# A change to a kernel

A Trainium2 kernel in raw Bass. Each change is traced through the code before it is run; then its result is given, and at the end why.

## The inputs

From the reference program:

~~~python
D_MODEL = 1024
BATCH = 1
SEQ = 256
DEPTH = 2
N_MIXERS = 4
N_MEM = 256
EPS = 1e-6
NEG = -1e30
D_FF = ((8 * D_MODEL // 3 + 255) // 256) * 256
POOL_WINDOWS = (2, 4, 8, 16)
POOL_GROUP = D_MODEL // len(POOL_WINDOWS)
NSA_HEADS = 16
NSA_KV_HEADS = 4
NSA_HEAD_DIM = D_MODEL // NSA_HEADS
NSA_CMP_BLOCK = 32
NSA_CMP_STRIDE = 16
NSA_SEL_BLOCK = 64
NSA_N_SELECT = 16
NSA_WINDOW = 512
NSA_CMP_HIDDEN = 4 * NSA_HEAD_DIM
NSA_Q_BLOCK = 64
NSA_KV_WIDTH = NSA_KV_HEADS * NSA_HEAD_DIM
NSA_FORCE = 1e4
NSA_IN_WIDTH = D_MODEL + 6 * NSA_KV_WIDTH + 3 * NSA_HEADS
GLA_HEADS = 4
GLA_DK = D_MODEL // 2 // GLA_HEADS
GLA_DV = D_MODEL // GLA_HEADS
GLA_GATE_RANK = 16
GLA_TAU = 16.0
GLA_CHUNK = 64
GLA_IN_WIDTH = 2 * GLA_HEADS * GLA_DK + 2 * GLA_HEADS * GLA_DV + GLA_GATE_RANK
CONV_WIDTH = 31
XATTN_HEADS = 4
XATTN_HEAD_DIM = D_MODEL // XATTN_HEADS
F32 = jnp.float32
DEPTH_2 = 1
HEAD_DIM = 64
DIFF_HEADS = 4
DIFF_V_DIM = 2 * HEAD_DIM
DSA_HEADS = 4
DSA_LATENT = 128
def setup_inputs(seed=0):
    out = dict(first_inputs(seed))
    for name, value in second_inputs(seed + 1).items():
        if name != "x":
            out[name + "_2"] = value
    return out
def setup_inputs(seed=0):
    import zlib
    import numpy as np
    out = dict(_drawn_inputs(seed))
    spreads = {}
    factors = {'ffn1_norm': 3.989,
     'mix_norm': 3.039,
     'xattn_norm': 8.0,
     'mem_norm': 8.0,
     'ffn2_norm': 5.268,
     'pool_b': 2.711,
     'norm_mix_2': 4.531,
     'gate_b_2': 8.0,
     'diff_lambda_2': 6.101,
     'diff_subln_2': 8.0,
     'dsa_kv_norm_2': 8.0,
     'norm_mlp_2': 3.582}
    for name, (base, spread) in spreads.items():
        noise = np.random.default_rng([zlib.crc32(name.encode()), seed]).standard_normal(out[name].shape)
        drawn = base * np.exp(spread * noise) if base else spread * noise
        out[name] = __import__('jax').numpy.asarray(drawn.astype(out[name].dtype))
    for name, factor in factors.items():
        out[name] = (out[name] * factor).astype(out[name].dtype)
    return out
~~~

## The kernel

This version passes the check below. Parts that the changes do not touch are left out, as marked.

~~~python
import math
from contextlib import ExitStack
import numpy as np
import concourse.bass as bass
from concourse import mybir
F32 = mybir.dt.float32
F32R = mybir.dt.float32r
ALU = mybir.AluOpType
ACT = mybir.ActivationFunctionType
AX = mybir.AxisListType.X
P = 128
D = 1024
S = 256
T = S // P
# ... lines 15 to 23 left out
N_CMP, CMP_BLOCK, CMP_STRIDE, CMP_HID = 15, 32, 16, 256
COLS = dict(aq=0, ak=512, av=1024, bq=1536, bkv=2048, biq=2176, bik=2432, biw=2464,
            cq=2472, ck=2728, cv=2984, g=3240)
N_BUCKETS, MAX_DISTANCE = 32, 128
TOPK = 64
LAM_INIT = 0.8 - 0.6 * math.exp(-0.3 * 0)
POOL_WINDOWS = (2, 4, 8, 16)
C_IDENT, C_FLIP, C_CAUSAL, C_CMP, C_VIS = 0, 128, 256, 512, 544
C_HOT, C_BAND, C_END = 546, 930, 930 + 4 * 384
def constant_table():
    c = np.zeros((P, C_END), np.float32)
    i = np.arange(P)
    c[i, C_IDENT + i] = 1.0
    c[i, C_FLIP + 127 - i] = 1.0
    q, k = i[:, None], i[None, :]
    c[:, C_CAUSAL + 128:C_CAUSAL + 256] = np.where(k <= q, 0.0, NEG)
    n = np.arange(N_CMP)
    for t in range(T):
        end = n * CMP_STRIDE + CMP_BLOCK - 1
        c[:, C_CMP + 16 * t:C_CMP + 16 * t + N_CMP] = np.where(end[None, :] <= 128 * t + q, 0.0, NEG)
    c[:, C_VIS] = i >= CMP_BLOCK - 1
    dist = 255 - np.arange(384)
    half = N_BUCKETS // 2
    nf = np.maximum(dist, 1).astype(np.float32)
    large = half + (np.log(nf / np.float32(half)) / np.float32(math.log(MAX_DISTANCE / half))
                    * np.float32(N_BUCKETS - half)).astype(np.int32)
    bucket = np.where(dist < half, dist, np.minimum(large, N_BUCKETS - 1))
    bucket = np.where(dist < 0, N_BUCKETS, bucket)
    c[bucket, C_HOT + np.arange(384)] = 1.0
    for w, win in enumerate(POOL_WINDOWS):
        for tile, to in ((0, np.arange(S)), (1, np.arange(P, S))):
            frm = tile * P + i
            gap = to[None, :] - frm[:, None]
            cnt = np.minimum(to + 1, win).astype(np.float32)
            m = np.where((gap >= 0) & (gap < win), np.float32(1) / cnt[None, :], 0) - (gap == 0)
            at = C_BAND + 384 * w + 256 * tile
            c[:, at:at + len(to)] = m
    return c
class Uses:
    def __init__(self):
        self.n = [0] * SLOTS
    def next(self, slot):
        self.n[slot] += 1
        return self.n[slot]
class Count:
    def __init__(self):
        self.n = 0
    def next(self, k=1):
        self.n += k
        return self.n
def build(nc, A, out, upto=None):
    ds = bass.ds
    with ExitStack() as ctx:
        def sb(name, shape, dt=F32):
            return ctx.enter_context(nc.sbuf_tensor(name, shape, dt))
        def sem(name):
            return ctx.enter_context(nc.semaphore(name))
        raw = sb("raw", [P, SLOTS, SLAB])
        whi = sb("whi", [P, SLOTS, SLAB], F32R)
        wlo = sb("wlo", [P, SLOTS, SLAB], F32R)
        x = sb("x", [P, T, D])
        xn = sb("xn", [P, T, D])
        aT_hi = sb("aT_hi", [P, KD, S], F32R)
        aT_lo = sb("aT_lo", [P, KD, S], F32R)
        hs = sb("hs", [P, T, 512])
        hT_hi = sb("hT_hi", [P, 4, S], F32R)
        hT_lo = sb("hT_lo", [P, 4, S], F32R)
        gain = sb("gain", [P, 2, D])
        cst = sb("cst", [P, C_HOT])
        area = sb("area", [P, 14000])
        zero = sb("zero", [P, 512], F32R)
        small = sb("small", [P, 64])
        ps = ctx.enter_context(nc.psum_tensor("ps", [P, 8, 512], F32))
        ident = cst[:, C_IDENT:C_IDENT + 128]
        ssq, var, rstd = small[:, 0:2], small[:, 2:4], small[:, 4:6]
        minus_half = small[:, 6:8]
        nmx, den, rec = small[:, 8:14], small[:, 14:20], small[:, 20:26]
        landed = [sem(f"landed{s}") for s in range(SLOTS)]
        hi_ready = [sem(f"hi_ready{s}") for s in range(SLOTS)]
        lo_ready = [sem(f"lo_ready{s}") for s in range(SLOTS)]
# ... lines 104 to 110 stand in the diff
        pool_step, act_step, dve_step = sem("pool_step"), sem("act_step"), sem("dve_step")
        act_evac, dve_evac = sem("act_evac"), sem("dve_evac")
        gate_half, silu_made, hid_made = sem("gate_half"), sem("silu_made"), sem("hid_made")
        hid_turned, hT_hi_made, hT_made = sem("hid_turned"), sem("hT_hi_made"), sem("hT_made")
        scored, maxed, exped, weighed = sem("scored"), sem("maxed"), sem("exped"), sem("weighed")
        probs_turned, probs_kept, pv_done = sem("probs_turned"), sem("probs_kept"), sem("pv_done")
        o_hi, o_kept = sem("o_hi"), sem("o_kept")
        cmp_scored, cmp_centred, cmp_exped, cmp_weighed = (sem(f"cmp_{n}") for n in ("scored", "centred", "exped", "weighed"))
        cmp_turned, cmp_kept = sem("cmp_turned"), sem("cmp_kept")
        cmp_hid_turned, cmp_hid_kept = sem("cmp_hid_turned"), sem("cmp_hid_kept")
        pos_in, w2_in, gelu_made, cmp_made = (sem(n) for n in ("pos_in", "w2_in", "gelu_made", "cmp_made"))
        cond_in, cond_made = sem("cond_in"), sem("cond_made")
        ada_landed, ada_used, ada_out = ([sem(f"{n}{b}") for b in range(2)] for n in ("ada_landed", "ada_used", "ada_out"))
        ada_in, ada_summed, ones_made = sem("ada_in"), sem("ada_summed"), sem("ones_made")
        hot_in, dist_made, dist_out, skew_in = (sem(n) for n in ("hot_in", "dist_made", "dist_out", "skew_in"))
        lam_summed, row_in, gate_b_in, bias_turned = (sem(n) for n in ("lam_summed", "row_in", "gate_b_in", "bias_turned"))
        summed, powered, index_scored, lat_kept = (sem(n) for n in ("summed", "powered", "index_scored", "lat_kept"))
        branch_done, branch_kept, mask_row = sem("branch_done"), sem("branch_kept"), sem("mask_row")
        stored, relu_made, index_read = sem("stored"), sem("relu_made"), sem("index_read")
        kT = area[:, 0:2048].rearrange("p (k s) -> p k s", k=KD)
        vm = area[:, 2048:4096].rearrange("p (t d) -> p t d", t=T)
        qT = area[:, 4096:6144].rearrange("p (k s) -> p k s", k=KD)
        PT = area[:, 6144:8192]
        pool_b = area[:, 6144:7168]
        pool_s = area[:, 7168:8192]
        band = area[:, 8192:8192 + 4 * 384].rearrange("p (w c) -> p w c", w=4)
        xnf = xn[:, :, :].rearrange("p t n -> p (t n)")
        hsf = hs[:, :, :].rearrange("p t n -> p (t n)")
        Pb = [xnf[:, 512 * b:512 * b + 512] for b in range(3)]
        ksT = area[:, 6144:7168].rearrange("p (g s) -> p g s", g=4)
        kwT = area[:, 7168:8192].rearrange("p (g s) -> p g s", g=4)
        vs = area[:, 8192:8704].rearrange("p (t n) -> p t n", t=T)
        vw = area[:, 8704:9216].rearrange("p (t n) -> p t n", t=T)
        gates = area[:, 9216:9312].rearrange("p (t n) -> p t n", t=T)
        blk = area[:, 9344:11264].rearrange("p (v j g n) -> p v j g n", v=2, j=16, g=4)
        nsaP = [area[:, 9344 + 2048 * b:11392 + 2048 * b].rearrange("p (r n) -> p r n", r=4) for b in range(2)]
        nsaPc = [a.rearrange("p (r n) -> p r n", r=4) for a in (area[:, 13440:13952], hsf[:, 512:1024])]
        cmpP = hsf[:, 0:512].rearrange("p (t h n) -> p t h n", t=T, h=NSA_H)[:, :, :, 0:N_CMP]
        cmp_max, cmp_rec = (xnf[:, c:c + 32].rearrange("p (t h) -> p t h", t=T) for c in (1888, 1920))
        pos_rows, posT = hsf[0:32, 0:128], hsf[:, 128:160]
        hidT = hsf[:, 160:400].rearrange("p (v h n) -> p v h n", v=2, h=2)
        cmp_pieces = ((0, 900 + P), (900 + P, 1920 - 900 - P))
        hid_rows = [xnf[0:4 * N_CMP, 256 * v:256 * v + 256] for v in range(2)]
        w2k = hsf[:, 400:656].rearrange("p (h n) -> p h n", h=2)
        w2v = hsf[:, 656:784].rearrange("p (h n) -> p h n", h=2)
        kcT = xnf[:, 1568:1628]
        vcmp = xnf[0:15, 1628:1884]
        aTf_hi = aT_hi[:, :, :].rearrange("p k s -> p (k s)")
        aTf_lo = aT_lo[:, :, :].rearrange("p k s -> p (k s)")
        yT = area[:, 0:2048].rearrange("p (k s) -> p k s", k=KD)
        yTf = area[:, 0:2048]
        mod = area[:, 0:3072]
        out_gate = area[:, 2048:3072]
        bgate = area[:, 3072:9216].rearrange("p (t n) -> p t n", t=T)
        aqT = area[:, 9216:10240].rearrange("p (k s) -> p k s", k=4)
        akT = area[:, 10240:11264].rearrange("p (k s) -> p k s", k=4)
        av = area[:, 11264:12288].rearrange("p (t n) -> p t n", t=T)
        bqT = area[:, 9216:10240].rearrange("p (k s) -> p k s", k=4)
        kvn = area[:, 10240:10496].rearrange("p (t n) -> p t n", t=T)
        iqT = area[:, 10496:11008].rearrange("p (k s) -> p k s", k=2)
        ikT = area[:, 11008:11264]
        cqT = area[:, 11264:11776].rearrange("p (k s) -> p k s", k=2)
        ckT = area[:, 11776:12288].rearrange("p (k s) -> p k s", k=2)
        cv = area[:, 12288:12800].rearrange("p (t n) -> p t n", t=T)
        iw = area[:, 12800:12816].rearrange("p (t n) -> p t n", t=T)
        bias = area[:, 12816:13840].rearrange("p (h k) -> p h k", h=4)
        kvT = area[:, 1536:1792]
        w_uv = area[:, 1792:2048].rearrange("p (h e) -> p h e", h=4)
        oA = hsf.rearrange("p (t h e) -> p t h e", t=T, h=4)
        PTd = hsf.rearrange("p (h m q) -> p h m q", h=4, m=2)
        skew = gain[:, 1, :].rearrange("p (h k) -> p h k", h=4)
        PTu = [xnf[:, 1056 + 256 * b:1312 + 256 * b] for b in range(2)]
        o_lat, score_part = xnf[:, 1056:1568], xnf[:, 1568:1824]
        sel = [yT[:, 4:5 + t, P * t:P * t + P] for t in range(T)]
        index_bank = (2, 3, 6, 7)
        work = [xnf[:, 1056:1184], xnf[:, 1184:1440]]
        top8 = [xnf[:, 1824:1832], xnf[:, 1960:1968]]
        subln, kv_gain = xnf[:, 1568:1696], xnf[:, 1832:1960]
        condT = area[:, 13952:13960]
        ada_turns = [(range(0, 2), 1), (range(2, 10), 1), (range(10, 12), 0)]
# ... lines 191 to 213 left out
        def program(e):
            for l in L:
                e.norm(5 * l, mem=True)
# ... lines 217 to 264 left out
        def _(sp):
            uses = Uses()
            stages = Count()
            def slab(slot, halves, n=None):
                if n is None:
                    n = uses.next(slot)
                if not (type(n) is int and n == 1):
                    sp.wait_ge(lo_ready[slot], n - 1)
                for dst, src in halves:
                    sp.dma_start(dst, src).then_inc(landed[slot], 16)
# ... lines 275 to 285 left out
            def ada_slabs(turn):
                w = A["ada_w_2"][0].rearrange("(k p) n -> p k n", p=P)
                for c in ada_turns[turn][0]:
                    for s in range(2):
                        if c == ada_turns[turn][0][0]:
                            sp.wait_ge(lo_ready[2 + s], uses.n[2 + s])
                        else:
                            sp.wait_ge(ada_used[s], c)
                        d = raw[:, 2 + s, :].rearrange("p (k n) -> p k n", k=4)
                        for j in range(2):
                            sp.dma_start(d[:, 2 * j:2 * j + 2, :], w[:, 4 * s + 2 * j:4 * s + 2 * j + 2, 512 * c:512 * c + 512])\
# ... lines 297 to 300 left out
            class Sp:
                def norm(self, m, mem=False, turn=True, keep=False, modulate=False):
                    stages.next()
                def kv(self, l):
                    stages.next()
                    for c in range(4):
                        chunk(A["xattn_w_kv"][l], 512 * c, 512, 2 * (c % 2))
                        if l == 0 and c < T:
                            sp.dma_start(x[:, c, :], A["x"][0, c * P:(c + 1) * P, :]).then_inc(x_in, 16)
                def ffn(self, w_in, w_out):
# ... lines 311 to 325 left out
                    with sp.Fori(1, rounds) as i:
# ... lines 327 to 345 left out
                def project(self, w, gated=False):
                    stages.next()
                    if not gated:
                        for s in range(2):
                            sp.wait_ge(ada_used[s], ada_seen[s])
# ... lines 351 to 355 left out
                    for c in range(2):
                        chunk(w, 512 * c, 512, 2 * c)
                    for c, c0 in enumerate((1024, 1280, 1536, 2048)):
                        chunk(w, c0, 256, 2 * (c % 2))
                    wv = w.rearrange("(k p) n -> p k n", p=P)
                    for s in range(2):
                        d = raw[:, s, :].rearrange("p (k h n) -> p k h n", k=4, h=2)
                        slab(s, [(d[:, :, h, :], wv[:, 4 * s:4 * s + 4, c0:c0 + 256]) for h, c0 in enumerate((1792, 2304))])
                    chunk(w, 2560, 48, 2)
                def nsa_compress(self):
                    stages.next()
                    for v in range(2):
                        w = A["nsa_cmp_w1"][0, v].rearrange("(j p) n -> p j n", p=P)
                        for s in range(2):
                            d = raw[:, 2 * v + s, :].rearrange("p (j n) -> p j n", j=8)
                            slab(2 * v + s, [(d[:, 4 * j:4 * j + 4, :], w[:, 8 * s + 4 * j:8 * s + 4 * j + 4, :])
                                             for j in range(2)])
                def nsa_attend(self):
                    stages.next()
                    chunk(A["nsa_w_o"][0], 0, 512, 0)
                    ada_slabs(1)
                def skip(self, *_):
                    stages.next()
                ada = diff_bias = diff = latent = dsa = skip
                def moba(self):
                    stages.next(2)
                def wide_inputs(self):
                    stages.next()
                    w = A["w_in_2"][0]
                    chunk(w, COLS["g"], 512, 0)
                    pieces(w, [(0, COLS["biq"], 256)] + [(256 + 32 * j, COLS["bik"], 32) for j in range(4)]
                           + [(384, COLS["biw"], 8)], 392, 2)
                    for c in range(1, 6):
                        chunk(w, COLS["g"] + 512 * c, 512, 2 * ((c + 1) % 2))
                    for c, n in enumerate(("aq", "ak", "av"), 7):
                        chunk(w, COLS[n], 512, 2 * (c % 2))
                def sparse_inputs(self):
                    stages.next(2)
                    w = A["w_in_2"][0]
                    chunk(w, COLS["bq"], 512, 0)
                    pieces(w, [(0, COLS["bkv"], P), (P, COLS["cv"], 256)], 384, 2)
                    chunk(w, COLS["cq"], 512, 0)
                def merge(self):
                    stages.next()
                    a = A["w_br_a_2"][0].rearrange("(k p) n -> p k n", p=P)
                    for s in range(2):
                        d = raw[:, s, :].rearrange("p (k n) -> p k n", k=4)
                        slab(s, [(d[:, 2 * j:2 * j + 2, :], a[:, 2 * j:2 * j + 2, 512 * s:512 * s + 512]) for j in range(2)])
                    for s, n in ((2, "w_br_b_2"), (3, "w_br_c_2")):
                        w = A[n][0].rearrange("(k p) n -> p k n", p=P)
                        d = raw[:, s, :].rearrange("p (k n) -> p k n", k=2)
                        slab(s, [(d[:, j:j + 1, :], w[:, j:j + 1, :]) for j in range(2)])
                def mlp(self):
                    stages.next()
                    rounds = 8
                    wi = A["w_ff1_2"][0].rearrange("(k p) n -> p k n", p=P)
                    wo = A["w_ff2_2"][0].rearrange("(k p) n -> p k n", p=P)
                    base = list(uses.n)
                    def up(i):
                        for s in range(2):
                            d = raw[:, s, :].rearrange("p (k n) -> p k n", k=4)
                            slab(s, [(d[:, 2 * j:2 * j + 2, :], wi[:, 4 * s + 2 * j:4 * s + 2 * j + 2, ds(512 * i, 512)])
                                     for j in range(2)], base[s] + i + 1)
                    def down(i, first=2):
                        for s in range(2):
                            d = raw[:, first + s, :].rearrange("p (k n) -> p k n", k=2)
                            slab(first + s, [(d[:, j:j + 1, :], wo[:, ds(4 * i + 2 * s + j, 1), :]) for j in range(2)],
                                 base[2 + s] + i + 1 if first == 2 else None)
                    up(0)
                    with sp.Fori(1, rounds) as i:
                        up(i)
                        down(i - 1)
                    for s in range(4):
                        uses.n[s] += rounds - s // 2
                    down(rounds - 1, 0)
                def end(self):
                    sp.wait_ge(stage_act, stages.n)
                    sp.wait_ge(stage_dve, stages.n)
                def cut(self):
                    if upto != "mix_0":
# ... lines 436 to 441 stand in the diff
                sp.dma_start(out[0, t * P:(t + 1) * P, :], x[:, t, :]).then_inc(stored, 16)
            sp.wait_ge(stored, 16 * T)
        @block.gpsimd
        def _(pool):
            stages, steps = Count(), Count()
            squares = Count()
            def enter():
                if stages.n:
                    pool.wait_ge(stage_act, stages.n)
                    pool.wait_ge(stage_dve, stages.n)
                stages.next()
            def load_gain(m):
                pool.dma_start(gain[:, m % 2, :], gains[m].unsqueeze(0).to_broadcast([P, D])).then_inc(gain_in[m % 2], 16)
            def power(src, dst, n, mean):
                pool.tensor_scalar(var8[:, 0:n], src, 1.0 / mean, EPS, ALU.mult, ALU.add).then_inc(pool_step, 1)
                pool.wait_ge(pool_step, steps.next())
                return pool.tensor_tensor(dst, var8[:, 0:n], minus_half8[:, 0:n], ALU.pow)
            def spread(to, row, done):
                pool.dma_start(to, row.unsqueeze(0).to_broadcast([P, row.shape[0]])).then_inc(done, 16)
            def load_skew(b):
                pool.dma_start(skew, bass.AP(dist_dram.tensor, 4 * 384 * b, [[1, P], [384, 4], [1, S]])).then_inc(skew_in, 16)
            def store_ada(turn):
                cs, buf = ada_turns[turn]
                for c in cs:
                    pool.wait_ge(ada_used[1], c + 1)
                    pool.dma_start(ada_dram[c], ada_acc(c, buf)).then_inc(ada_out[c % 2], 16)
                for b in range(2):
# ... lines 469 to 475 stand in the diff
                    for t in range(T):
                        pool.wait_ge(squared, squares.next())
                        power(ssq[:, t:t + 1], rstd[:, t:t + 1], 1, D).then_inc(rstd_made, 1)
                        pool.wait_ge(rstd_made, 2 * m + t + 1)
                    if m + 1 < len(gains):
                        load_gain(m + 1)
                    self.norms = m + 1
                    if m == 9:
                        self.load_ada(0)
                        pool.dma_start(hot, A["constants"][0:33, C_HOT:C_HOT + 384]).then_inc(hot_in, 16)
                        pool.dma_start(rel[0:32], A["rel_bias_2"]).then_inc(hot_in, 16)
                        pool.memset(rel[32:33], NEG).then_inc(mask_row, 1)
                        pool.wait_ge(mask_row, 1)
                        spread(lam_in, A["diff_lambda_2"][0].rearrange("a d -> (a d)"), hot_in)
                def kv(self, l):
                    enter()
                    if l == 0:
                        pool.dma_start(condT, A["c_2"].rearrange("a (k p) -> p (a k)", p=P), allow_slow_non_contiguous=True)\
                            .then_inc(cond_in, 16)
                def ffn(self, w_in, w_out):
                    enter()
                    if self.norms == 2:
                        pool.dma_start(pool_b, A["pool_b"][0].unsqueeze(0).to_broadcast([P, D])).then_inc(mix_in, 16)
                        pool.dma_start(pool_s, A["pool_scale"][0].unsqueeze(0).to_broadcast([P, D])).then_inc(mix_in, 16)
                        pool.dma_start(area[:, 8192:8192 + 4 * 384], A["constants"][:, C_BAND:C_END]).then_inc(mix_in, 16)
                    if self.norms == 5:
                        load_mem()
                def pool(self):
                    enter()
                def query(self, l):
                    enter()
                def cross(self, l):
                    enter()
                    store_ada(2 * l)
                def project(self, w, gated=False):
                    enter()
                    if gated:
                        self.load_ada(1)
                def load_ada(self, part):
                    pool.dma_start(ada_parts, ada_dram[6 * part:6 * part + 6].rearrange("c p n -> p c n")).then_inc(ada_in, 16)
                    spread(ada_bias, A["ada_b_2"][0][3072 * part:3072 * part + 3072], ada_in)
                def nsa_inputs(self):
                    enter()
                    pool.dma_start(pos_rows, A["nsa_cmp_pos"][0].rearrange("v (j a) d -> (v j) (a d)", a=2))\
                        .then_inc(pos_in, 16)
                    for to, v in ((w2k[:, :, 0:64], 0), (w2k[:, :, 64:128], 0), (w2v, 1)):
                        pool.dma_start(to, A["nsa_cmp_w2"][0, v].rearrange("(h p) n -> p h n", p=P)).then_inc(w2_in, 16)
                def nsa_compress(self):
                    enter()
                def nsa_attend(self):
                    enter()
                    store_ada(1)
                def ada(self, part):
                    enter()
                    pool.memset(ones, 1.0).then_inc(ones_made, 1)
                    pool.wait_ge(ones_made, part + 1)
                    if part == 0:
                        pool.wait_ge(dist_made, 2)
                        pool.dma_start(dist_dram, dist_rows).then_inc(dist_out, 16)
                def wide_inputs(self):
                    enter()
                    for t in range(T):
                        spread(bgate[:, t, :], A["gate_b_2"][0], gate_b_in)
                    pool.wait_ge(dist_out, 16)
                    load_skew(0)
                    spread(subln, A["diff_subln_2"][0], row_in)
                def diff_bias(self):
                    enter()
                def diff(self):
                    enter()
                    load_skew(1)
                def sparse_inputs(self):
                    enter()
                    pool.wait_ge(summed, 1)
                    power(ss8, rstd8, 8, P).then_inc(powered, 1)
                    spread(kv_gain, A["dsa_kv_norm_2"][0], row_in)
                    pool.dma_start(w_uv, A["dsa_w_uv_2"][0].rearrange("h r e -> r h e")).then_inc(row_in, 16)
                    enter()
                def latent(self):
                    enter()
                    load_skew(2)
                    pool.wait_ge(summed, 3)
                    power(ss8[:, 0:2], rstd8[:, 0:2], 2, P).then_inc(powered, 1)
                def dsa(self, t):
                    enter()
                def moba(self):
                    enter()
                    enter()
                def merge(self):
                    enter()
                def mlp(self):
                    enter()
                def end(self):
# ... lines 569 to 575 stand in the diff
            pool.memset(minus_half, -0.5).then_inc(pool_step, 1)
            pool.memset(zero.bitcast(F32)[:, :], 0.0).then_inc(zero_made, 1)
            pool.wait_ge(pool_step, steps.next())
            program(Pool())
        @block.scalar
        def _(act):
            stages, steps, uses, done = Count(), Count(), Uses(), Uses()
            c_sq, c_turned, c_ffn = Count(), Count(), Count()
            units, groups = Count(), Count()
            def enter(updates_x=False):
                if stages.n:
                    act.wait_ge(stage_dve, stages.n)
                    act.wait_ge(stage_act, stages.n)
                stages.next()
                fresh[0] = updates_x
                x_updates.next(int(updates_x))
            fresh, x_updates = [False], Count()
            def leave():
                act.drain().then_inc(stage_act, 1)
            arrived = [0] * SLOTS
            def split(slot, n=None, doubled=False, transfers=2):
                if n is None:
                    n = uses.next(slot)
                if type(n) is int:
                    arrived[slot] += 16 * transfers
                    act.wait_ge(landed[slot], arrived[slot])
                else:
                    act.wait_ge(landed[slot], 32 * n + (arrived[slot] - 32 * uses.n[slot]))
                if not (type(n) is int and n == 1):
                    act.wait_ge(consumed[slot], n - 1)
                to, of = twice(slot) if doubled else (whi[:, slot, :], raw[:, slot, :])
                act.activation(to, of, ACT.Copy).then_inc(hi_ready[slot], 1)
            def chunks(count, evac, doubled=(), transfers=(), after=None):
                for c in range(count):
                    if c + 1 == count and count % 2 == 0:
                        next_slabs()
                    if c + 1 < count:
                        for s in range(2):
                            split(2 * ((c + 1) % 2) + s, doubled=c + 1 in doubled,
                                  transfers=dict(transfers).get(c + 1, 2))
                    pair = 2 * (c % 2)
                    done.next(pair)
                    act.wait_ge(consumed[pair + 1], done.next(pair + 1))
                    evac(c, 4 * (chunk_no.n % 2)).then_inc(act_evac, 1)
                    chunk_no.next()
                    if after:
                        after(c)
            chunk_no = Count()
            def next_slabs():
                for s in range(2):
                    split(s)
            def turned(banks):
                for b in range(banks):
                    act.wait_ge(rows_turned, c_turned.next())
                    t, k = b // 2, 4 * (b % 2)
                    act.activation(aT_hi[:, k:k + 4, t * P:(t + 1) * P],
                                   ps[:, b, :].rearrange("p (k n) -> p k n", k=4), ACT.Copy).then_inc(aT_hi_made, 1)
            class Act:
                def norm(self, m, mem=False, turn=True, keep=False, modulate=False):
                    early = fresh[0]
                    if early:
                        act.wait_ge(x_half, x_updates.n)
                        act.wait_ge(stage_act, stages.n)
                        stages.next()
# ... lines 640 to 651 stand in the diff
                            act.wait_ge(squared, c_sq.n)
                        junk = hs[:, :, :].rearrange("p t n -> p (t n)") if mem else xn[:, t, :]
                        act.activation(junk, src[:, t, :], ACT.Square, accum_out=ssq[:, t:t + 1])\
                           .then_inc(squared, 1)
                        c_sq.next()
                    if m == 0:
                        next_slabs()
                    if turn:
                        turned(4)
                    leave()
                def kv(self, l):
                    enter()
                    def evac(c, b):
                        if c < 2:
                            return act.activation(kT[:, 4 * c:4 * c + 2, :], ps[:, b, :], ACT.Copy)
                        return act.activation(vm[:, 0, 512 * (c - 2):512 * (c - 1)], ps[:, b, :], ACT.Copy)
                    chunks(4, evac)
                    leave()
                def ffn(self, w_in, w_out):
                    enter(updates_x=True)
                    rounds = FF // HI
                    ub, db, fb = list(uses.n), list(done.n), c_ffn.n
                    def first_half(i):
                        act.wait_ge(gate_half, fb + i + 1)
                        act.activation(hs[:, 0, 0:HI], ps[:, 4, 0:HI], ACT.Silu).then_inc(silu_made, 1)
                        act.wait_ge(consumed[1], db[1] + i + 1)
                        act.activation(hs[:, 1, 0:HI], ps[:, 5, 0:HI], ACT.Silu).then_inc(silu_made, 1)
                    def second_half(i):
                        act.wait_ge(hid_turned, fb + i + 1)
                        act.activation(hT_hi[:, 0:2, :], ps[:, 6, :], ACT.Copy).then_inc(hT_hi_made, 1)
                    with act.Fori(0, rounds - 1) as i:
                        split(0, ub[0] + i + 1)
                        first_half(i)
                        split(1, ub[1] + i + 1)
                        second_half(i)
                        split(2, ub[2] + i + 1)
                    for s in range(3):
                        uses.n[s] += rounds - 1
                        arrived[s] += 32 * (rounds - 1)
                    split(3)
                    first_half(rounds - 1)
                    second_half(rounds - 1)
                    for s in range(4):
                        done.n[s] += (rounds, rounds, rounds - 1, 1)[s]
                    next_slabs()
                    c_ffn.next(rounds)
                    leave()
                def pool(self):
                    enter(updates_x=True)
                    act.wait_ge(cond_in, 16)
                    act.activation(condT, condT, ACT.Silu).then_inc(cond_made, 1)
                    split(2)
                    for b in range(4):
                        act.wait_ge(rows_turned, c_turned.next())
                        act.activation(aT_hi[:, 2 * b:2 * b + 2, :], ps[:, b, :], ACT.Copy).then_inc(aT_hi_made, 1)
                    done.next(2)
                    leave()
                def query(self, l):
                    enter()
                    chunks(2, lambda c, b: act.activation(qT[:, 4 * c:4 * c + 2, :], ps[:, b, :], ACT.Copy,
                                                          scale=1.0 / 16))
                    leave()
                def cross(self, l):
                    enter()
                    def exps(u):
                        U = units.n + u
                        act.wait_ge(maxed, U + 1)
                        if u >= 3:
                            act.wait_ge(probs_turned, U - 2)
                        act.activation(Pb[u % 3][:, 0:S], ps[:, u % 3, 0:S], ACT.Exp, bias=nmx[:, 2 * (u % 3):2 * (u % 3) + 1],
                                       accum_out=den[:, 2 * (u % 3):2 * (u % 3) + 1]).then_inc(exped, 1)
                    def keep(u):
                        h, t = u // 2, u % 2
                        act.wait_ge(probs_turned, units.n + u + 1)
                        if h >= 2:
                            act.wait_ge(pv_done, groups.n + h - 1)
                        act.activation(PTc(h)[:, :, t * P:(t + 1) * P],
                                       ps[:, 3 + u % 2, 0:S].rearrange("p (m q) -> p m q", m=2),
                                       ACT.Copy).then_inc(probs_kept, 1)
                    def out_hi(h):
# ... lines 732 to 1009 left out
        def _(dve):
# ... lines 1011 to 1079 left out
            class Dve:
                def norm(self, m, mem=False, turn=True, keep=False, modulate=False):
                    enter()
                    dve.wait_ge(gain_in[m % 2], 16 * (m // 2 + 1))
                    src = xn if mem else x
                    to = x if keep else xn
# ... lines 1086 to 1088 left out
                    for t in range(T):
# ... lines 1090 to 1092 left out
                        if modulate:
                            step(last)
                            last = dve.tensor_tensor(xn[:, t, :], xn[:, t, :], mod[:, 0:1024], ALU.add)
# ... lines 1096 to 1149 left out
                def pool(self):
# ... lines 1151 to 1160 left out
                    for b in range(4):
                        t, c = b // 2, slice(512 * (b % 2), 512 * (b % 2) + 512)
                        step(dve.tensor_tensor(xn[:, t, c], ps[:, 4 + b, :], pool_s[:, c], ALU.mult))
                        last = dve.tensor_tensor(x[:, t, c], x[:, t, c], xn[:, t, c], ALU.add)
# ... lines 1165 to 1520 left out
                def merge(self):
# ... lines 1522 to 1529 left out
                    for br in range(3):
                        dve.wait_ge(branch_done, 4 + br)
                        for t in range(T):
                            g = bgate[:, t, 1024 * br:1024 * br + 1024].rearrange("p (c n) -> p c n", c=2)
                            y = ps[:, 4 * (br % 2) + 2 * t:4 * (br % 2) + 2 * t + 2, :]
                            m = xn[:, t, :].rearrange("p (c n) -> p c n", c=2)
# ... lines 1536 to 1540 left out
                        if br:
                            dve.wait_ge(branch_kept, 3 + br + 1)
                            for t in range(T):
                                g = bgate[:, t, 1024 * br:1024 * br + 1024]
                                last = dve.tensor_tensor(xn[:, t, :], xn[:, t, :], g, ALU.add)
# ... lines 1546 to 1549 left out
                def mlp(self):
# ... lines 1551 to 1569 left out
                    for t in range(T):
                        y = xn[:, t, :]
# ... lines 1572 to 1591 left out
        def _(pe):
# ... lines 1593 to 1632 left out
            def turn_rows(normed=None):
                for b in range(4):
# ... lines 1635 to 1637 left out
                    for k in range(4):
                        f = 4 * (b % 2) + k
                        last = pe.transpose(ps[:, b, P * k:P * k + P], xn[:, t, P * f:P * f + P], ident)
                    last.then_inc(rows_turned, 1)
            class Pe:
                def norm(self, m, mem=False, turn=True, keep=False, modulate=False):
# ... lines 1644 to 1701 left out
                def pool(self):
                    enter()
                    pe.wait_ge(mix_in, 48)
                    for b in range(4):
                        for j in range(2):
                            k = 2 * b + j
                            o = ps[:, b, S * j:S * j + S]
                            pe.matmul(o, xn[:, 0, P * k:P * k + P], band[:, k // 2, 0:S], start=True, stop=False)
                            last = pe.matmul(o[:, P:S], xn[:, 1, P * k:P * k + P], band[:, k // 2, S:S + P],
# ... lines 1711 to 2106 left out
            pe.wait_ge(const_in, 16)
            pe.wait_ge(zero_made, 1)
            program(Pe())
_NAMES = ["x", "mem", "ffn1_norm", "ffn1_w_in", "ffn1_w_out", "mix_norm", "xattn_norm", "mem_norm", "xattn_w_q",
# ... lines 2111 to 2121 left out
    A = {n: nc.dram_tensor(f"in_{n}", a.shape, F32, kind="ExternalInput").ap() for n, a in arrays.items()}
# ... lines 2123 to 2126 left out
~~~

## The check

Each version is built for the chip and then run in the instruction-level simulator with its race detector on. The run must end, and the outputs must be finite and agree with the reference within bounds. A version can fail by a data race, a semaphore race, a deadlock, NaN or inf, wrong values, a read of memory that it has not written, or a refusal by the build. The simulator fills memory that was never written with NaN and refuses most reads of bytes that still belong to an earlier tile.

## Change 1, to the kernel above

~~~diff
--- before.py
+++ after.py
@@ -104,7 +104,7 @@
         consumed = [sem(f"consumed{s}") for s in range(SLOTS)]
         stage_act, stage_dve = sem("stage_act"), sem("stage_dve")
         x_half = sem("x_half")
-        x_in, mem_in, const_in, gain_in = sem("x_in"), sem("mem_in"), sem("const_in"), [sem(f"gain_in{b}") for b in range(2)]
+        x_in, mem_in, const_in, gain_in = sem("x_in"), [sem(f"mem_in{l}") for l in range(2)], sem("const_in"), [sem(f"gain_in{b}") for b in range(2)]
         zero_made, mix_in = sem("zero_made"), sem("mix_in")
         squared, rstd_made, rows_normed = sem("squared"), sem("rstd_made"), sem("rows_normed")
         rows_turned, aT_hi_made, aT_made = sem("rows_turned"), sem("aT_hi_made"), sem("aT_made")
@@ -436,6 +436,8 @@
                         chunk(A["xattn_w_q"][0], 0, 512, 0)
                     sp.wait_ge(stage_act, stages.n)
                     sp.wait_ge(stage_dve, stages.n)
+            for t in range(T):
+                sp.dma_start(xn[:, t, :], A["mem"][0, t * P:(t + 1) * P, :]).then_inc(mem_in[0], 16)
             sp.dma_start(cst[:, :], A["constants"][:, 0:C_HOT]).then_inc(const_in, 16)
             program(Sp())
             for t in range(T):
@@ -469,7 +471,7 @@
                     pool.wait_ge(ada_out[b], 16 * (cs[-1] + 1) // 2)
             def load_mem():
                 for t in range(T):
-                    pool.dma_start(xn[:, t, :], A["mem"][0, t * P:(t + 1) * P, :]).then_inc(mem_in, 16)
+                    pool.dma_start(xn[:, t, :], A["mem"][0, t * P:(t + 1) * P, :]).then_inc(mem_in[1], 16)
             class Pool:
                 def norm(self, m, mem=False, turn=True, keep=False, modulate=False):
                     enter()
@@ -569,7 +571,6 @@
                     pass
                 def cut(self):
                     pass
-            load_mem()
             load_gain(0)
             pool.memset(minus_half8, -0.5).then_inc(pool_step, 1)
             pool.wait_ge(pool_step, steps.next())
@@ -640,12 +641,12 @@
                         fresh[0] = False
                     else:
                         enter()
-                    if mem:
-                        act.wait_ge(mem_in, 32 * (m // 5 + 1))
                     if m == 1:
                         act.wait_ge(x_in, 16 * T)
                     src = xn if mem else x
                     for t in range(T):
+                        if mem:
+                            act.wait_ge(mem_in[m // 5], 16 * (t + 1) if m == 0 else 16 * T)
                         if early and t:
                             act.wait_ge(stage_dve, stages.n - 1)
                         if mem and t:
~~~

### Trace

1. The hunks in order.
   - Names: `mem_in` changes from one semaphore to a list of two, `mem_in[0]` and `mem_in[1]`.
   - SP preamble: two new `sp.dma_start(xn[:, t, :], A["mem"]...)` for t = 0, 1, each `.then_inc(mem_in[0], 16)`, placed before the `cst` load and `program(Sp())`.
   - `load_mem` on the gpsimd queue now increments `mem_in[1]`.
   - The preamble call `load_mem()` on gpsimd is removed; `load_gain(0)` is now first.
   - ScalarE `norm`: the wait `mem_in >= 32 * (m // 5 + 1)` ahead of the loop goes. Inside the t loop stands `act.wait_ge(mem_in[m // 5], 16 * (t + 1) if m == 0 else 16 * T)`.

2. Names and indices. `norm(5 * l, mem=True)` gives m = 0 and m = 5, so `m // 5` is 0 and 1, both inside the list. The printed uses of `mem_in` are all indexed. Lines in the Pe and Dve parts are left out, and the diff touches none of them. One more semaphore is made. The exact total cannot be formed from the printed text, but the printed names stay far below the 256 of a NeuronCore.

3. Legality of the moved DMA. `xn` is SBUF FP32 with 128 partitions and 1024 contiguous elements per row. The source is DRAM FP32, so there is no cast. SP may issue a plain load. A read by ScalarE is legal as before. This closes.

4. Is the destination free when SP issues? These are the first instructions of the SP program, and no printed preamble line writes `xn`. The gpsimd memsets go to `minus_half8`, `minus_half` and `zero`. The `minus_half8` definition is left out, but the removed `load_mem()` was also issued ahead of that memset with no wait between them. No new overlap appears in the printed lines.

5. The second load, for m = 5. `load_mem()` is still called in the Pool `ffn` when `self.norms == 5`, after `enter()` has waited on both stage semaphores. It makes two increments of 16 on `mem_in[1]`. ScalarE at m = 5 waits for 16 * T = 32 at t = 0 and again at t = 1. The value 32 needs both full DMAs. No hang and no early pass: this side is sound.

6. The first load, for m = 0, traced by values.
   - SP issues DMA a, `xn[:, 0, :]`, +16 on `mem_in[0]`; then DMA b, `xn[:, 1, :]`, +16 on `mem_in[0]`. No SP wait stands between them, so both are in flight.
   - ScalarE, t = 0: waits `mem_in[0] >= 16`, then `act.activation(junk, src[:, 0, :], ACT.Square, accum_out=ssq[:, 0:1])` reads DMA a's bytes.
   - ScalarE, t = 1: waits `mem_in[0] >= 32`, then reads `xn[:, 1, :]`.

   Does 16 mean that a has landed? The Trainium skill's DMA page says that a DMA's increment is made of +1 writes by engines that finish independently, and that completion is not FIFO per issuing engine. It warns that with two DMAs in flight on one semaphore, increments of the later can fill the earlier's count. Here 8 from a and 8 from b, or all 16 from b, meet the first wait. Being on the one SP queue does not help.

7. Could something else hold ScalarE back until a has landed? For m = 0, `fresh[0]` is False, so `enter()` runs, and with `stages.n` at 0 it waits on nothing. The `x_in` wait belongs to m == 1. The `if mem and t:` wait on `squared` orders only the second square behind the first, through `junk = hs`. The `const_in` wait is on TensorE. Nothing printed on the way to the t = 0 read names a's completion alone. The suspicion stands.

8. The old form against the new. The old single wait for 32 before the loop covered both loads; the new t = 1 wait for 32 still does. Only the intermediate value 16 is ambiguous. Passing code waits for whole totals where DMAs share a semaphore: `act.wait_ge(x_in, 16 * T)` and `pe.wait_ge(mix_in, 48)`; `landed[slot]` is awaited in steps of 32 for two transfers, and `slab` waits for `lo_ready[slot]` before refilling.

9. Other readers of `xn` at m = 0. The Dve norm wait lines are left out. Pool computes `rstd` after `squared`, which for t = 0 follows the weak wait. So no later step in that chain repairs it. The t = 1 square is safe by 32.

10. Deadlock: `mem_in[0]` reaches 32 with no precondition, and gain loading on gpsimd no longer sits behind memory loading. Nothing waits in a cycle.

11. Ranking. The wait for 16 on `mem_in[0]` can be met by increments of either of two unordered DMAs, on every schedule that the build issues. The resulting early read of `xn[:, 0, :]` is a data race that follows from it, and stale or NaN data is only possible. The forecast is a semaphore race at ScalarE's first wait in norm 0.

Verdict before the run: it fails with a semaphore race (chance of passing: 7 in 100).

### Result

The version failed with a semaphore race.

~~~text
SemaphoreRace: Activation (I-1070) waits for semaphore $120 mem_in0 >= 16, which can be met by SP (I-52) (incremented it to 16) and also by SP (I-53) (incremented it to 32): on hardware the wait may pass after either.
~~~

## Trying a fix

Step 6 found this. SP (I-52) and SP (I-53) are the loads of `xn[:, 0, :]` and `xn[:, 1, :]`; both increment `mem_in0`, which Activation (I-1070) awaits at 16. Each tile needs its own semaphore, since a single wait for 32 would undo the early square.

~~~diff
--- before.py
+++ after.py
@@ -105,5 +105,5 @@
         stage_act, stage_dve = sem("stage_act"), sem("stage_dve")
         x_half = sem("x_half")
-        x_in, mem_in, const_in, gain_in = sem("x_in"), [sem(f"mem_in{l}") for l in range(2)], sem("const_in"), [sem(f"gain_in{b}") for b in range(2)]
+        x_in, mem_in, const_in, gain_in = sem("x_in"), [sem(f"mem_in{l}") for l in range(T + 1)], sem("const_in"), [sem(f"gain_in{b}") for b in range(2)]
         zero_made, mix_in = sem("zero_made"), sem("mix_in")
         squared, rstd_made, rows_normed = sem("squared"), sem("rstd_made"), sem("rows_normed")
@@ -438,5 +438,5 @@
                     sp.wait_ge(stage_dve, stages.n)
             for t in range(T):
-                sp.dma_start(xn[:, t, :], A["mem"][0, t * P:(t + 1) * P, :]).then_inc(mem_in[0], 16)
+                sp.dma_start(xn[:, t, :], A["mem"][0, t * P:(t + 1) * P, :]).then_inc(mem_in[t], 16)
             sp.dma_start(cst[:, :], A["constants"][:, 0:C_HOT]).then_inc(const_in, 16)
             program(Sp())
@@ -472,5 +472,5 @@
             def load_mem():
                 for t in range(T):
-                    pool.dma_start(xn[:, t, :], A["mem"][0, t * P:(t + 1) * P, :]).then_inc(mem_in[1], 16)
+                    pool.dma_start(xn[:, t, :], A["mem"][0, t * P:(t + 1) * P, :]).then_inc(mem_in[T], 16)
             class Pool:
                 def norm(self, m, mem=False, turn=True, keep=False, modulate=False):
@@ -647,5 +647,5 @@
                     for t in range(T):
                         if mem:
-                            act.wait_ge(mem_in[m // 5], 16 * (t + 1) if m == 0 else 16 * T)
+                            act.wait_ge(mem_in[t if m == 0 else T], 16 if m == 0 else 16 * T)
                         if early and t:
                             act.wait_ge(stage_dve, stages.n - 1)
~~~

Each of `mem_in[0]` and `mem_in[1]` now gets one DMA's 16, so each wait in norm 0 names its own tile. `mem_in[T]` gets only the two later loads, both awaited at 32. The patch adds one semaphore; the printed names leave ample room below 256, though left-out lines may hold more. A left-out reader of `xn` without a chained wait could still show, which is unlikely because the squares precede `rstd_made`. Chance of passing: 92 in 100.

The patched version passed the check.

The run confirms that with one semaphore per tile of the first load, the moved load and the stepwise waits pass the check; the patched version was not run on a chip. The patch cures the fault and keeps both the load on SP and the early first square. It gives up only one more semaphore. The `mem_in[T]` pair keeps its full-total wait, and the printed code shows no other place to mend.

## Why change 1 failed

The rule is from the Trainium skill's DMA page: engines post their increments independently, so an intermediate count on a semaphore shared by DMAs in flight names neither of them. Before the change, `act.wait_ge(mem_in, 32 * (m // 5 + 1))` asked for the full total ahead of the loop. The same page reports stale partitions on trn2 from this pattern, so on a chip the first square could spoil `ssq` (not run).

The trace in hindsight. The forecast was right. Step 6 decided it, by asking whether 16 names the first load; step 7 found no other printed wait that holds ScalarE back. Step 9 says "The Dve norm wait lines are left out"; one of them, `dve.wait_ge(gain_in[m % 2], 16 * (m // 2 + 1))`, is printed, though it does not concern `mem_in`. Steps 4 and 10 rested partly on left-out lines. The patched version keeps the load on SP and the stepwise waits, so its pass settles for the checker the doubts about the early write to `xn` and about deadlock.

To carry over. When one wait for several DMAs on a shared semaphore is split into stepwise waits, check each intermediate value: with the DMAs in flight together, only the full total shows that any given one has landed, even when one queue issued them all. To wait for one of them alone while the others are in flight, give that one its own semaphore.
